# A change to a kernel

A Trainium2 kernel in raw Bass. Each change is traced through the code before it is run; then its result is given, and at the end why.

## The inputs

From the reference program:

~~~python
D_MODEL = 1024
BATCH = 1
SEQ = 512
DEPTH = 4
CTX_LEN = 256
GRID_W = 64
N_MIXERS = 3
EPS = 1e-6
GDN_HEAD_DIM = 128
GDN_QK_HEADS = D_MODEL // GDN_HEAD_DIM
GDN_V_HEADS = 2 * GDN_QK_HEADS
GDN_KEY_DIM = GDN_QK_HEADS * GDN_HEAD_DIM
GDN_VAL_DIM = GDN_V_HEADS * GDN_HEAD_DIM
GDN_CONV_DIM = 2 * GDN_KEY_DIM + GDN_VAL_DIM
GDN_IN_DIM = GDN_CONV_DIM + GDN_VAL_DIM + 4 * GDN_V_HEADS
GDN_CONV_WIDTH = 4
GDN_CHUNK = 64
LRU_WIDTH = D_MODEL
LRU_BLOCKS = 8
LRU_BLOCK = LRU_WIDTH // LRU_BLOCKS
LRU_CONV_WIDTH = 4
LRU_C = 8.0
ATT_HEAD_DIM = 64
ATT_Q_HEADS = D_MODEL // ATT_HEAD_DIM
ATT_KV_HEADS = ATT_Q_HEADS // 4
ATT_GROUP = ATT_Q_HEADS // ATT_KV_HEADS
ATT_Q_DIM = ATT_Q_HEADS * ATT_HEAD_DIM
ATT_KV_DIM = ATT_KV_HEADS * ATT_HEAD_DIM
ATT_IN_DIM = 2 * ATT_Q_DIM + 2 * ATT_KV_DIM
ATT_WINDOW = 128
ATT_BLOCK = 128
ROPE_BASE = 10000.0
N_GDN_LAYERS = (DEPTH + 2) // 3
N_LRU_LAYERS = (DEPTH + 1) // 3
N_ATT_LAYERS = DEPTH // 3
~~~

The reference program's inputs, by name, type and shape:

~~~text
x: float32 [1, 512, 1024]
c: float32 [1, 1024]
ctx: float32 [1, 256, 1024]
c_ctx: float32 [1024]
ada_w: float32 [4, 1024, 3072]
ada_b: float32 [4, 3072]
norm_pre: float32 [4, 1024]
norm_post: float32 [4, 1024]
gdn_w_in: float32 [2, 1024, 6208]
gdn_conv_w: float32 [2, 4, 4096]
gdn_a_log: float32 [2, 2, 16]
gdn_dt_bias: float32 [2, 2, 16]
gdn_g_norm: float32 [2, 128]
gdn_w_out: float32 [2, 2048, 1024]
lru_w_in: float32 [1, 1024, 2048]
lru_conv_w: float32 [1, 4, 1024]
lru_conv_b: float32 [1, 1024]
lru_w_ra: float32 [1, 2, 8, 128, 128]
lru_b_ra: float32 [1, 2, 1024]
lru_w_ri: float32 [1, 2, 8, 128, 128]
lru_b_ri: float32 [1, 2, 1024]
lru_lam: float32 [1, 2, 1024]
lru_w_out: float32 [1, 1024, 1024]
att_w_in: float32 [1, 1024, 2560]
att_sinks: float32 [1, 16]
att_w_out: float32 [1, 1024, 1024]
~~~

## The kernel

This version passes the check below. Parts that the changes do not touch are left out, as marked.

~~~python
from contextlib import ExitStack
import numpy as np
import concourse.bass as bass
from concourse import mybir
F32 = mybir.dt.float32
U32 = mybir.dt.uint32
BF16 = mybir.dt.bfloat16
ACT = mybir.ActivationFunctionType
ALU = mybir.AluOpType
AX = mybir.AxisListType
ds = bass.ds
D = 1024
P = 128
KD = D // P
SEQ, CTX = 512, 256
T = CTX + SEQ
NT = T // P
CT = CTX // P
DEPTH = 4
EPS = 1e-6
PARTS = ((0, CTX), (CTX, T))
GH = 8
GIN = 6208
LEVELS = 7
LRU_N = 8
AKV, AGRP, AHD, WIN = 4, 4, 64, 128
ROPE_BASE, GRID_W = 10000.0, 64
LNEXP = "natural_log_exp_and_others"
BIG = 1e30
LAYERS_RUN = DEPTH
# ... lines 31 to 58 left out
CST_W = 7 * P + 2 * SEQ + 3 * P
MASK_W = 2 * LEVELS * P // 2
class Sig:
    def __init__(self, env, name, per=1, step=1, loops=1):
        if name not in env.counted:
            sem = env.ctx.enter_context(env.nc.semaphore(name))
            env.counted[name] = [sem, per * step]
            env.raised.append((sem, per * step))
        entry = env.counted[name]
        self.sem, self.base = entry
        self.per, self.step, self.n = per, step, 0
        entry[1] += loops * per * step
    def at(self, h, k=None):
        k = self.per if k is None else k
        return h * (self.per * self.step) + (self.base + k * self.step)
    def next(self, h):
        self.n = self.n % self.per + 1
        return self.at(h, self.n)
def hold(env, eng):
    eng.sem_inc(env.held, 1)
# ... lines 79 to 81 left out
    def __getattr__(self, name):
        return self[name]
def build(nc, a):
    ctx = ExitStack()
    with ctx:
# ... lines 87 to 89 left out
        sb = lambda n, s, d=F32: ctx.enter_context(nc.sbuf_tensor(n, s, d))
# ... lines 91 to 105 left out
        env.arena = sb("arena", [P, env.arena_w])
        env.ps = ctx.enter_context(nc.psum_tensor("ps", [P, 8, 512], F32))
# ... lines 108 to 112 left out
        env.held = ctx.enter_context(nc.semaphore("held"))
        env.bar = ctx.enter_context(nc.semaphore("phase_done"))
# ... lines 115 to 127 left out
        def run(kind, eng):
            if kind == "gpsimd":
                for sem, first in env.raised:
                    eng.sem_inc(sem, first)
            for n, ph in enumerate(phases):
                if kind in ph:
                    ph[kind](eng)
                if n + 1 < len(phases):
                    eng.drain().then_inc(env.bar, 1)
                    eng.wait_ge(env.bar, 5 * (n + 1))
        block = ctx.enter_context(nc.Block())
        @block.sync
        def _(sp):
            run("sync", sp)
        @block.tensor
        def _(pe):
            run("tensor", pe)
        @block.scalar
        def _(act):
            run("scalar", act)
        @block.vector
        def _(dve):
            run("vector", dve)
        @block.gpsimd
        def _(pool):
            run("gpsimd", pool)
# ... lines 154 to 169 left out
def flat(ap):
    return ap.rearrange("p a b -> p (a b)")
C_ROW, CCTX_ROW, PRE_ROW, POST_ROW, CB_ROW, BRA_ROW, BRI_ROW = 0, 8, 16, 48, 80, 88, 104
ADAB_ROW, LAM_ROW, GN_ROW = 0, 96, 112
# ... lines 174 to 214 left out
    def tensor(pe):
        pe.wait_ge(loaded.sem, loaded.at(0))
        for b in range(5):
            mm = pe.transpose(env.ps[:, b // 4, (b % 4) * P:(b % 4 + 1) * P], v.rows[:, b, :], env.ident)
        mm.then_inc(turned.sem, 1)
    def scalar(act):
        act.wait_ge(dve_s.sem, dve_s.at(0))
        c = env.vec[:, 0, 0:16]
        act.activation(c, c, ACT.Silu).then_inc(act_s.sem, 1)
        act.wait_ge(act_s.sem, act_s.next(0))
        act.copy(env.stat[:, 0, 0:16], c).then_inc(act_s.sem, 1)
    return dict(sync=sync, vector=vector, tensor=tensor, scalar=scalar)
def flat_dram(ap):
    n = len(ap.shape)
    names = "abcdefgh"[:n]
    if n == 1:
        return ap
    return ap.rearrange(" ".join(names) + " -> (" + " ".join(names) + ")")
ADA_CHUNKS = 3 * D // 512
ADA_ARENA = [("w", (ADA_CHUNKS, KD, 512)), ("cc", (KD, 32)), ("part", (2, 512)), ("sel", (2,)), ("rows", (5, P))]
def ada_load(env, sp, v, wsem, layer, c):
    src = env.a["ada_w"].rearrange("l (k p) n -> l p k n", p=P)
    sp.dma_start(v.w[:, c], src[layer, :, :, c * 512:(c + 1) * 512].rearrange("o p k n -> (o p) k n")).then_inc(wsem[c].sem, 16)
def ada_phase(env):
    NCH = ADA_CHUNKS
# ... lines 240 to 247 left out
    def sync(sp):
        with sp.Fori(0, DEPTH - 1) as h:
            for c in range(NCH):
                sp.wait_ge(used.sem, used.at(h, c + 1))
                hold(env, sp)
                ada_load(env, sp, v, wsem, ds(h + 1, 1), c)
# ... lines 254 to 273 left out
    def scalar(act):
        with act.Fori(0, DEPTH) as h:
            for c in range(NCH):
                act.wait_ge(used.sem, used.at(h, c + 1))
                act.wait_ge(summed.sem, summed.at(h, c + 1 - 2))
                act.copy(v.part[:, c % 2], env.ps[:, c % 2, :]).then_inc(kept.sem, 1)
                act.wait_ge(kept.sem, kept.next(h))
# ... lines 281 to 306 left out
def norm_phase(env, l):
# ... lines 308 to 314 left out
    def scalar(act):
        for t in range(NT):
            act.activation(v.junk[:, t % 2], env.x[:, t], ACT.Square, accum_out=env.stat[:, 0, t:t + 1]).then_inc(sq.sem, 1)
            act.wait_ge(sq.sem, sq.next(0))
        act.wait_ge(dv.sem, dv.at(0, 1))
        act.activation(std, var, ACT.Sqrt).then_inc(sq.sem, 1)
        act.wait_ge(sq.sem, sq.next(0))
        for k in range(KD):
            act.wait_ge(tr.sem, tr.at(0, 2 * k + 2))
            act.activation(env.hT[:, k, CTX:T], env.ps[:, 2 * (k % 2) + 1, :], ACT.Identity,
                           bias=env.mod[:, l, k, 0:1], scale=env.amul[:, l, k, 0:1]).then_inc(ev_l.sem, 1)
            act.wait_ge(ev_l.sem, ev_l.next(0))
    def vector(dve):
# ... lines 328 to 333 left out
        for t in range(NT):
            dve.tensor_scalar(v.xn[:, t], env.x[:, t], env.stat[:, 3, t:t + 1], None, ALU.mult).then_inc(dv.sem, 1)
            dve.wait_ge(dv.sem, dv.next(0))
        for k in range(KD):
# ... lines 338 to 341 left out
    def tensor(pe):
        pe.wait_ge(dv.sem, dv.at(0))
        for k in range(KD):
            for s, (t0, t1) in enumerate(((0, CT), (CT, NT))):
                if k >= 2:
                    pe.wait_ge((ev_c, ev_l)[s].sem, (ev_c, ev_l)[s].at(0, k - 1))
                for t in range(t0, t1):
                    mm = pe.transpose(env.ps[:, 2 * (k % 2) + s, (t - t0) * P:(t - t0 + 1) * P],
                                      v.xn[:, t, k * P:(k + 1) * P], env.ident)
                mm.then_inc(tr.sem, 1)
    return dict(scalar=scalar, vector=vector, tensor=tensor)
def project(pe, env, slot, banks):
    for b, (t0, t1) in zip(banks, PARTS):
        for k in range(KD):
            mm = pe.matmul(env.ps[:, b, 0:t1 - t0], env.W[:, slot, k, :], env.hT[:, k, t0:t1],
                           start=(k == 0), stop=(k == KD - 1))
    return mm
def ones_sum(pe, env, src, banks):
    for b, (t0, t1) in zip(banks, PARTS):
        mm = pe.matmul(env.ps[:, b, 0:t1 - t0], env.ones, src[:, t0:t1], start=True, stop=True)
    return mm
PADW = T + 6
PAD_AT = (2, 4 + CTX)
CONVW = T + 2
def conv(dve, acc, pad, w, sig, h):
    dve.tensor_scalar(acc[:, 0:CONVW], pad[:, 0:CONVW], w(0), None, ALU.mult).then_inc(sig.sem, 1)
    dve.wait_ge(sig.sem, sig.next(h))
    for j in range(1, 4):
        dve.scalar_tensor_tensor(acc[:, 0:CONVW], pad[:, j:j + CONVW], w(j), acc[:, 0:CONVW],
                                 ALU.mult, ALU.add).then_inc(sig.sem, 1)
        dve.wait_ge(sig.sem, sig.next(h))
class Seq:
    def __init__(self, env, name, keys, step=1, inner=None):
        if name not in env.counted:
            sem = env.ctx.enter_context(env.nc.semaphore(name))
            env.counted[name] = [sem, step]
            env.raised.append((sem, step))
        entry = env.counted[name]
        self.name, self.keys = name, list(keys)
        self.sem, self.base, self.step, self.n = entry[0], entry[1], step, 0
        self.place = {key: i for i, key in enumerate(self.keys)}
        self.units = {key[0] for key in self.keys} if inner is None else set(inner)
        entry[1] += step * len(self.keys)
    def at(self, *key):
        if key not in self.place:
            assert key[0] not in self.units, (self.name, key)
            return self.base
        return self.base + self.step * (self.place[key] + 1)
    def up(self, *key):
        assert self.keys[self.n] == key, (self.name, self.keys[self.n], key)
        self.n += 1
        return self.sem, self.step
GU = 2 * GH
POS = 20
FILL = (8, 7, 3, 6, 4, 4, 5, 6, 2, 6, 4, 4, 5, 6, 2, 2, 6, 4, 2, 99)
AFTER = {"x": 12, "G": 16, "k": 16, "t": 16}
SPLIT = {2: (0, 6, 8), 4: (0, 3, 5, 7, 8), 6: (0, 2, 4, 5, 6, 7, 8)}
COST = {"E": (0.4, 0.52, 0.52, 0.52), "0": (1,) * 8, "1": (2,) * 8, "G": (0.52,) * 3, "t": (0.26,) * 3, "k": (0.26,) * 3}
def fill_plan():
    plan, done, uses, before, last_in = {}, {}, [], {}, {}
    for n in range(-2, GU + 1):
        unit, tile = 0 <= n + 1 < GU, n < 2 * GH - 2
        steps, bank = [], 6
        def add(use, b, lo=0, hi=None):
            cost = COST[use[0]] if use[0] in COST else COST[use[1]] if use[0] in "XVZ" else ((1,), (2,))[int(use[1])]
            hi = len(cost) if hi is None else hi
            if lo == 0:
                before[n, use] = (b, last_in.get(b))
                last_in[b] = (n, use)
            steps.extend((use, i, len(cost), cost[i]) for i in range(lo, hi))
        order = [f"E{i}" for i in range(4)] * unit + ["X0", "X1"] * tile + ["o0", "o1"] * (0 <= n - 1 < GU)
        order += ["V0", "V1"] * unit + ["x0", "x1"] * tile + ["Z0"] * unit
        for use in order:
            add(use, bank)
            bank = 13 - bank
        small = ["G0", "G1"] * tile + ["k0", "k1"] * (tile and n % 2) + ["t0", "t1"] * unit
        for i, use in enumerate(small):
            if unit:
                add("Z1", bank, *SPLIT[len(small)][i:i + 2])
                add(use, 13 - bank)
            else:
                add(use, bank)
                bank = 13 - bank
        spent, goal, at = 0.0, 0.0, 0
        for p in range(POS):
            goal += FILL[p]
            here = []
            while at < len(steps) and spent < goal and p >= AFTER.get(steps[at][0][0], 0):
                here.append(steps[at][:3])
                spent += steps[at][3]
                at += 1
            plan[n, p] = here
            done[n, p] = [use for use, i, k in here if i == k - 1]
            uses += [(n, use) for use in done[n, p]]
        assert at == len(steps)
    return plan, done, uses, before
def gdn_phase(env, l, j):
    a = env.a
    w_in = a["gdn_w_in"][j]
    NEG, KDEC, DCH = range(3)
    v = carve(env, [("pad", (2, PADW)), ("acc", (2, CONVW)), ("q", (T,)), ("k", (T,)), ("kS", (T,)), ("sq", (T,)),
                    ("vtok", (NT, P)), ("ktok", (NT, P)), ("sz", (2, T)), ("KK", (NT, P)), ("QK", (NT, P)),
                    ("OT", (2, T)), ("S", (2, P)), ("R", (2, P)), ("V", (2, P)), ("VK", (2, P)), ("offneg", (P,)),
                    ("NAT", (NT, P), 2), ("MF", (NT, P), 2), ("MT", (NT, P), 2), ("QKD", (NT, P), 4),
                    ("Xb", (NT, P), 2), ("NATb", (NT, P), 2), ("Mb", (NT, P), 2), ("MTb", (NT, P), 2),
                    ("EL", (T,)), ("ER", (T,)), ("capb", (2, P)), ("table", (3 * NT * 2, 16))])
    NAT, MF, MT, Xb, NATb, Mb, MTb = v.NAT, v.MF, v.MT, v.Xb, v.NATb, v.Mb, v.MTb
    QKD = [[v.QKD[2 * u + d] for d in range(2)] for u in range(2)]
    qdw = env.W[:, 3:6].rearrange("p a b c -> p (a b c)").rearrange("p (i c n) -> p i c n", i=4, c=NT)
    QD = [[qdw[:, 2 * u + d] for d in range(2)] for u in range(2)]
    plan, done, uses, before = fill_plan()
    U = range(GU)
    SLOTS = range(-2, GU + 1)
    TILES = range(-2, 2 * GH - 2)
    BOTH = range(2)
    seq = lambda name, keys, step=1: Seq(env, "gdn_" + name, keys, step)
    t_w = seq("t_w", [("w",)], 16)
    t_ld = seq("t_ld", [(k,) for k in ("dt0", "dt1", "al0", "al1")], 16)
    t_set = seq("t_set", [(k,) for k in ("sgn", "neg", "zero", "wpad", "r1", "r0f", "r0b", "pad", "xb0", "xb1", "el", "er", "off",
                                         "capf", "capb", "hot0", "hot1")])
    t_pad = seq("t_pad", [("w",)])
    t_mm = seq("t_mm", [(k,) for k in ("rows", "turn", "total")])
    t_dve = seq("t_dve", [(k,) for k in ("z0", "z1", "abs", "pos", "sp", "g", "gcf", "gcb", "lnb", "ngc", "tok0", "tok1",
                                         "kd0", "kd1", "kt0", "kt1", "neg")])
    t_act = seq("t_act", [(k,) for k in ("al", "e1", "l1", "eg", "neg0", "neg1", "kdec", "dch0", "dch1")])
    t_row = seq("t_row", [(d, k) for d in BOTH for k in range(4)], 16)
    wx = seq("w_x", [(n,) for n in TILES], 16)
    wv = seq("w_v", [(m,) for m in U], 16)
    wz = seq("w_z", [(m,) for m in U], 16)
    el = seq("el", [(m, i) for m in U for i in range(4)], 16)
    eg = seq("eg", [(m, d) for m in U for d in BOTH], 16)
    st = seq("st", [(m,) for m in U], 16)
    ad = Seq(env, "gdn_fill_done", uses, inner=range(GU - 2))
    aev = Seq(env, "gdn_fill_kept", uses, inner=range(GU - 2))
    natd = seq("nat", [(m, d) for m in U for d in BOTH])
    natb = seq("natb", [(m, d) for m in U for d in BOTH])
    nati = seq("nati", [(m, d) for m in U for d in BOTH])
    minit = seq("minit", [(m, d, k) for m in U for d in BOTH for k in "mt"])
    inx = seq("inx", [(m, lv, d) for m in U for lv in range(LEVELS) for d in BOTH])
# ... lines 481 to 509 left out
    ZC, KC_, QC, VC = 4096, 1024, 0, 2048
    BW = [1, 0] + list(range(NT - 1, CT - 1, -1))
    def chunk(d, s):
        return s if d == 0 else BW[s]
# ... lines 514 to 517 left out
    def half_cols(t, s, par):
        return t.rearrange("p c (b two s) -> p c b two s", two=2, s=s)[:, :, :, par, :]
    def sc_col(kind, c, m, d):
        return v.table[:, (kind * NT + c) * 2 + d, m:m + 1]
    def unit(d, c):
        return env.ps[:, 2 * d + c // 3, (c % 3) * P:(c % 3 + 1) * P]
    def both_banks(d):
        return env.ps[:, 2 * d:2 * d + 2, 0:384]
    def halves(t):
        return t.rearrange("p (i c) n -> p i (c n)", i=2)
    def cols(c):
        return slice(c * P, (c + 1) * P)
    def padcols(c):
        o = PAD_AT[0] + c * P if c < CT else PAD_AT[1] + (c - CT) * P
        return slice(o, o + P)
    tab = v.table.rearrange("p (k c d) n -> p k c d n", k=3, c=NT)
    R0, R1, R2, R3, R4, R5 = (flat(t) for t in (MF[0], MF[1], MT[0], MT[1], NAT[0], NAT[1]))
    tokT = QKD[0][0]
    hot = QKD[0][1]
    sgn, dtc, alc = (env.stat[:, 6, i:i + 1] for i in range(3))
    wraw, wpad = env.W[:, 3, :, 0:64], env.W[:, 4]
    def sync(sp):
        wk = w_in.rearrange("(k p) n -> p k n", p=P)
        def load_x(n):
            h = (n + 2) // 2
            c = (KC_ if n % 2 == 0 else QC) + h * P
            sp.dma_start(env.W[:, 0], wk[:, :, c:c + P]).then_inc(*wx.up(n))
        def load_v(m):
            sp.dma_start(env.W[:, 1], wk[:, :, VC + m * P:VC + (m + 1) * P]).then_inc(*wv.up(m))
        def load_z(m):
            sp.dma_start(env.W[:, 2], wk[:, :, ZC + m * P:ZC + (m + 1) * P]).then_inc(*wz.up(m))
        def load_el(m):
            for d in BOTH:
                sp.dma_start(v.EL[32 * d + 1:32 * d + 3], a["rows"][d, m, 1:3]).then_inc(*el.up(m, 2 * d))
                sp.dma_start(v.ER[32 * d:32 * d + 1], a["rows"][d, m, 0:1]).then_inc(*el.up(m, 2 * d + 1))
        sp.dma_start(wraw, wk[:, :, GIN - 64:GIN]).then_inc(*t_w.up("w"))
        load_x(-2)
        load_v(0)
        load_z(0)
        sp.wait_ge(t_set.sem, t_set.at("zero"))
        column = lambda t, d: a[t][j, d:d + 1].rearrange("o n -> n o")
        for d in BOTH:
            sp.dma_start(dtc[32 * d:32 * d + 16], column("gdn_dt_bias", d)).then_inc(*t_ld.up(f"dt{d}"))
        for d in BOTH:
            sp.dma_start(alc[32 * d:32 * d + 16], column("gdn_a_log", d)).then_inc(*t_ld.up(f"al{d}"))
        sp.wait_ge(t_dve.sem, t_dve.at("ngc"))
        sp.wait_ge(t_act.sem, t_act.at("eg"))
        for d in BOTH:
            for k, src in enumerate((R2[32 * d:32 * d + 16], R4[32 * d:32 * d + 16], R2[64 + 32 * d:64 + 32 * d + 16],
                                     R5[32 * d:32 * d + 16])):
                sp.dma_start(a["rows"][d, :, k], src).then_inc(*t_row.up(d, k))
        sp.wait_ge(t_row.sem, t_row.at(1, 3))
        sp.wait_ge(t_set.sem, t_set.at("er"))
        load_el(0)
        for n in SLOTS:
            m = n + 1
            if 0 <= m < GU:
                sp.wait_ge(ro.sem, ro.at(m - 2, NT - 1, 1))
                sp.wait_ge(qdd.sem, qdd.at(m - 1, 1))
                for d in BOTH:
                    sp.dma_start(flat(QD[m % 2][d]), a["rows"][d, m, 3].partition_broadcast(P)).then_inc(*eg.up(m, d))
            if 0 <= m and m + 1 < GU:
                sp.wait_ge(ad.sem, ad.at(n, "E3"))
                load_el(m + 1)
            if n + 1 in TILES:
                sp.wait_ge(ad.sem, ad.at(n, "X1"))
                load_x(n + 1)
            if n - 1 in U:
                sp.wait_ge(og.sem, og.at(n - 1, 1))
                sp.dma_start(a["scratch"][n - 1], v.OT[:, (n - 1) % 2]).then_inc(*st.up(n - 1))
# ... lines 588 to 593 left out
    def tensor(pe):
        ps = env.ps
        pe.wait_ge(t_pad.sem, t_pad.at("w"))
        project(pe, env, 4, (0, 1)).then_inc(*t_mm.up("rows"))
        pe.wait_ge(t_dve.sem, t_dve.at("lnb"))
        for c in range(NT):
            mm = pe.transpose(ps[:, 2 + c // 4, cols(c % 4)], R2[:, cols(c)], env.ident)
        mm.then_inc(*t_mm.up("turn"))
        pe.wait_ge(t_dve.sem, t_dve.at("tok1"))
        pe.wait_ge(t_set.sem, t_set.at("hot1"))
        for d in BOTH:
            mm = pe.matmul(ps[:, 4 + d, 0:NT * 16], hot[:, d], tokT[:, :, 32 * d:32 * d + 16], start=True, stop=True)
        mm.then_inc(*t_mm.up("total"))
        pe.wait_ge(t_act.sem, t_act.at("dch1"))
        pe.wait_ge(t_dve.sem, t_dve.at("neg"))
        def fill(n, use, i, steps):
            m, part = n + 1, int(use[1])
            b, prev = before[n, use]
            t0, t1 = PARTS[part % 2]
            if i == 0 and prev:
                pe.wait_ge(aev.sem, aev.at(*prev))
            if use[0] == "E":
                d, half = part // 2, part % 2
                if i == 0:
                    pe.wait_ge(el.sem, el.at(m, 3))
                    mm = pe.matmul(ps[:, b, 0:384], env.identb[:], v.capb[:, d].unsqueeze(1).broadcast_to([P, 3, P]),
                                   start=True, stop=True, skip_group_check=True)
                else:
                    c = 3 * half + i - 1
                    mm = pe.matmul(ps[:, b, cols(i - 1)], v.EL[32 * d:32 * d + 3, cols(c)], v.ER[32 * d:32 * d + 3, cols(c)],
                                   start=False, stop=True, skip_group_check=True)
            elif use[0] in "XVZ":
                slot = "XVZ".index(use[0])
                if i == 0 and part == 0:
                    sig, key = ((wx, n), (wv, m), (wz, m))[slot]
                    pe.wait_ge(sig.sem, sig.at(key))
                mm = pe.matmul(ps[:, b, 0:t1 - t0], env.W[:, slot, i, :], env.hT[:, i, t0:t1], start=(i == 0), stop=(i == KD - 1))
            elif use[0] in "ox":
                if use[0] == "o":
# ... lines 633 to 651 left out
        def levels(m, p):
# ... lines 653 to 686 left out
            elif p in (15, 18):
                for d in BOTH:
# ... lines 689 to 694 left out
                    for c in range(NT):
                        pe.matmul(unit(d, c), NAT[d][:, c], MF[d][:, c], start=True, stop=False)
                        mm = pe.matmul(unit(d, c), env.identb[:], env.identb[:], start=False, stop=True)
                    mm.then_inc(*rf.up(m, "r0" if p == 15 else "r1", d))
            else:
                for d in BOTH:
# ... lines 701 to 711 left out
        def scan(m, p):
            s = p // 3 if p != 1 else 0
            for d in BOTH:
                c = chunk(d, s)
                if p % 3 == 0:
                    pe.wait_ge(rue.sem, rue.at(m, s - 1, d, "o"))
                    pe.wait_ge(ksd.sem, ksd.at(m // 2))
                    pe.matmul(ps[:, 4 + d, 0:P], v.kS[:, cols(c)], v.S[:, d], start=True, stop=True).then_inc(*rks.up(m, s, d))
                elif p % 3 == 1:
                    if s == 0:
# ... lines 722 to 748 left out
    def scalar(act):
        ps = env.ps
# ... lines 751 to 753 left out
        act.activation(alc, alc, ACT.Exp).then_inc(*t_act.up("al"))
        act.wait_ge(t_dve.sem, t_dve.at("abs"))
        act.activation(R1, R1, ACT.Exp, scale=-1.0).then_inc(*t_act.up("e1"))
        act.wait_ge(t_act.sem, t_act.at("e1"))
        act.activation(R1, R1, ACT.Ln, bias=env.epsc[:, 3:4]).then_inc(*t_act.up("l1"))
        act.wait_ge(t_dve.sem, t_dve.at("gcb"))
        act.activation(R5[0:64], R2[0:64], ACT.Exp).then_inc(*t_act.up("eg"))
        act.wait_ge(t_dve.sem, t_dve.at("tok1"))
        for d in BOTH:
            act.activation(tab[:, NEG, :, d], tokT[:, :, 32 * d:32 * d + 16], ACT.Exp).then_inc(*t_act.up(f"neg{d}"))
        act.wait_ge(t_dve.sem, t_dve.at("kt1"))
        act.activation(tab[:, KDEC], tab[:, KDEC], ACT.Exp).then_inc(*t_act.up("kdec"))
# ... lines 766 to 769 left out
        def keep(n, use):
# ... lines 771 to 777 left out
            if use[0] == "E":
                d, half = part // 2, part % 2
                act.wait_ge(ro.sem, ro.at(m - 2, NT - 1, d))
                act.activation(QKD[m % 2][d][:, 3 * half:3 * half + 3], three, ACT.Exp).then_inc(*aev.up(n, use))
            elif use[0] == "X":
                act.wait_ge(convx.sem, convx.at(n - 1, 3))
                act.copy(v.pad[:, 0, padded], src).then_inc(*aev.up(n, use))
            elif use[0] == "V":
                act.wait_ge(convv.sem, convv.at(m - 1, 3))
                act.wait_ge(ad.sem, ad.at(n - 1, "t1"))
                act.copy(v.pad[:, 1, padded], src).then_inc(*aev.up(n, use))
            elif use[0] == "Z":
                act.wait_ge(og.sem, og.at(m - 2, 1))
                act.activation(v.sz[:, m % 2, t0:t1], src, ACT.Silu).then_inc(*aev.up(n, use))
            elif use[0] == "G":
                if n % 2 == 0:
# ... lines 794 to 803 left out
            else:
                sc, e = (1.0 / P, 0) if use[0] == "o" else (1.0, 0) if n % 2 == 0 else (float(P), 1)
                act.activation(v.sq[:, t0:t1], src, ACT.Ln, scale=sc, bias=env.epsc[:, e:e + 1]).then_inc(*aev.up(n, use))
                if part == 1:
                    act.wait_ge(aev.sem, aev.at(n, use))
                    done_sig = ors.up(n - 1) if use[0] == "o" else xrs.up(n)
                    act.activation(v.sq, v.sq, ACT.Exp, scale=-0.5).then_inc(*done_sig)
        def levels(m, p):
            for d in BOTH:
# ... lines 813 to 821 left out
                elif p == 14:
                    act.wait_ge(inm.sem, inm.at(m, LEVELS - 1, d, "m"))
                    act.copy(MF[d], Mb[d]).then_inc(*m0f.up(m, d))
                elif p in (15, 18):
                    i = 0 if p == 15 else 1
                    act.wait_ge(rf.sem, rf.at(m, "r0" if p == 15 else "r1", d))
                    act.copy(halves(Xb[d]), both_banks(d)).then_inc(*rev.up(m, i, d))
                elif p == 17:
                    act.wait_ge(m1.sem, m1.at(m, "t", d))
                    act.copy(MTb[d], MT[d]).then_inc(*mtb.up(m, d))
        def values(m, s):
            for d in BOTH:
                c = chunk(d, s)
                act.wait_ge(rv.sem, rv.at(m, s, d))
                if s < NT - 1:
                    act.activation(v.VK[:, d], ps[:, 4 + d, P:2 * P], ACT.Copy,
                                   scale=sc_col(KDEC, c, m, d)).then_inc(*rve.up(m, s, d, "k"))
                act.copy(v.V[:, d], ps[:, 4 + d, P:2 * P]).then_inc(*rve.up(m, s, d, "v"))
        def silu_x(n):
            h = (n + 2) // 2
            act.wait_ge(convx.sem, convx.at(n, 3))
            act.wait_ge(ad.sem, ad.at(n - 1, "G1"))
            if n % 2 == 0:
                act.wait_ge(ad.sem, ad.at(n - 1, "k1"))
                act.wait_ge(ksd.sem, ksd.at(h - 1))
            else:
                act.wait_ge(qdd.sem, qdd.at(n, 1))
            for i, (t0, t1) in enumerate(PARTS):
                act.activation((v.k if n % 2 == 0 else v.q)[:, t0:t1], v.acc[:, 0, t0 + 2 * i:t1 + 2 * i],
                               ACT.Silu).then_inc(*sx.up(n, i))
        def silu_v(m):
            act.wait_ge(convv.sem, convv.at(m, 3))
            for i, (t0, t1) in enumerate(PARTS):
                act.activation(v.pad[:, 1, PAD_AT[i]:PAD_AT[i] + t1 - t0], v.acc[:, 1, t0 + 2 * i:t1 + 2 * i],
                               ACT.Silu).then_inc(*sv.up(m, i))
# ... lines 857 to 874 left out
    def vector(dve):
        ps = env.ps
        dve.memset(sgn, 1.0).then_inc(*t_set.up("sgn"))
        dve.wait_ge(t_set.sem, t_set.at("sgn"))
        dve.memset(sgn[64:P], -1.0).then_inc(*t_set.up("neg"))
        dve.memset(env.stat[:, 6, 1:3], 0.0).then_inc(*t_set.up("zero"))
        dve.memset(wpad, 0.0).then_inc(*t_set.up("wpad"))
        dve.wait_ge(t_set.sem, t_set.at("wpad"))
        dve.wait_ge(t_w.sem, t_w.at("w"))
        dve.tensor_copy(wpad.rearrange("p k (g x) -> p k g x", g=4)[:, :, :, 0:16],
                        wraw.rearrange("p k (g x) -> p k g x", g=4)).then_inc(*t_pad.up("w"))
        dve.memset(R3[0:64], 1.0).then_inc(*t_set.up("r1"))
        dve.wait_ge(t_set.sem, t_set.at("r1"))
        dve.memset(R3[0:32].rearrange("p (c n) -> p c n", n=P)[:, :, 0:1], 0.0).then_inc(*t_set.up("r0f"))
        dve.memset(R3[32:64].rearrange("p (c n) -> p c n", n=P)[:, :, P - 1:P], 0.0).then_inc(*t_set.up("r0b"))
        dve.memset(v.pad, 0.0).then_inc(*t_set.up("pad"))
        dve.memset(Xb[0], 0.0).then_inc(*t_set.up("xb0"))
        dve.memset(Xb[1], 0.0).then_inc(*t_set.up("xb1"))
        dve.memset(v.EL, 1.0).then_inc(*t_set.up("el"))
        dve.memset(v.ER, 1.0).then_inc(*t_set.up("er"))
        dve.tensor_scalar(v.offneg, env.ident, -1.0, None, ALU.add).then_inc(*t_set.up("off"))
        dve.tensor_copy(v.capb[:, 0], env.cap_f).then_inc(*t_set.up("capf"))
        dve.tensor_copy(v.capb[:, 1], env.cap_b).then_inc(*t_set.up("capb"))
        dve.tensor_copy(hot[:, 0], env.ident[:, P - 1:P].broadcast_to([P, P])).then_inc(*t_set.up("hot0"))
        dve.tensor_copy(hot[:, 1], env.ident[:, 0:1].broadcast_to([P, P])).then_inc(*t_set.up("hot1"))
        dve.wait_ge(t_mm.sem, t_mm.at("rows"))
        dve.wait_ge(t_ld.sem, t_ld.at("al1"))
        for i, (t0, t1) in enumerate(PARTS):
            dve.tensor_scalar(R0[:, t0:t1], ps[:, i, 0:t1 - t0], sgn, dtc, ALU.mult, ALU.add).then_inc(*t_dve.up(f"z{i}"))
        dve.wait_ge(t_dve.sem, t_dve.at("z1"))
        dve.scalar_tensor_tensor(R1, R0, -1.0, R0, ALU.mult, ALU.max).then_inc(*t_dve.up("abs"))
        dve.wait_ge(t_dve.sem, t_dve.at("abs"))
        dve.tensor_scalar(R0, R0, 0.0, None, ALU.max).then_inc(*t_dve.up("pos"))
        dve.wait_ge(t_dve.sem, t_dve.at("pos"))
        dve.wait_ge(t_act.sem, t_act.at("l1"))
        dve.tensor_tensor(R0, R0, R1, ALU.add).then_inc(*t_dve.up("sp"))
        dve.wait_ge(t_dve.sem, t_dve.at("sp"))
        dve.tensor_scalar(R0, R0, alc, -1.0, ALU.mult, ALU.mult).then_inc(*t_dve.up("g"))
        dve.wait_ge(t_dve.sem, t_dve.at("g"))
        dve.wait_ge(t_set.sem, t_set.at("r0b"))
        dve.tensor_tensor_scan(R2[0:32], R3[0:32], R0[0:32], 0.0, ALU.mult, ALU.add).then_inc(*t_dve.up("gcf"))
        dve.tensor_tensor_scan(R2[32:64][:, ::-1], R3[32:64][:, ::-1], R0[32:64][:, ::-1], 0.0,
                               ALU.mult, ALU.add).then_inc(*t_dve.up("gcb"))
        dve.tensor_copy(R2[64:P], R0[64:P]).then_inc(*t_dve.up("lnb"))
        dve.wait_ge(t_dve.sem, t_dve.at("lnb"))
        dve.tensor_scalar(R4[0:64], R2[0:64], -1.0, None, ALU.mult).then_inc(*t_dve.up("ngc"))
        dve.wait_ge(t_mm.sem, t_mm.at("turn"))
        dve.tensor_copy(tokT[:, 0:4], ps[:, 2, :].rearrange("p (c n) -> p c n", n=P)).then_inc(*t_dve.up("tok0"))
        dve.tensor_copy(tokT[:, 4:6], ps[:, 3, 0:2 * P].rearrange("p (c n) -> p c n", n=P)).then_inc(*t_dve.up("tok1"))
        dve.wait_ge(t_dve.sem, t_dve.at("tok1"))
        for d in BOTH:
            dve.tensor_tensor(tab[:, KDEC, :, d], tokT[:, :, 64 + 32 * d:80 + 32 * d], tokT[:, :, 32 * d:32 * d + 16],
                              ALU.subtract).then_inc(*t_dve.up(f"kd{d}"))
        dve.wait_ge(t_mm.sem, t_mm.at("total"))
        dve.wait_ge(t_dve.sem, t_dve.at("kd1"))
# ... lines 930 to 932 left out
        dve.wait_ge(t_act.sem, t_act.at("dch1"))
        dve.tensor_scalar(tab[:, NEG], tab[:, NEG], -1.0, None, ALU.mult).then_inc(*t_dve.up("neg"))
        dve.wait_ge(t_dve.sem, t_dve.at("neg"))
        convt = env.vec[:, 2 + j, :].rearrange("p (w t) -> p w t", w=4)
        def conv(i, tile, sig, key):
            col = lambda w: convt[:, w, tile:tile + 1]
            acc, pad = v.acc[:, i], v.pad[:, i]
            dve.tensor_scalar(acc[:, 0:CONVW], pad[:, 0:CONVW], col(0), None, ALU.mult).then_inc(*sig.up(key, 0))
            for w in range(1, 4):
                dve.wait_ge(sig.sem, sig.at(key, w - 1))
                dve.scalar_tensor_tensor(acc[:, 0:CONVW], pad[:, w:w + CONVW], col(w), acc[:, 0:CONVW],
                                         ALU.mult, ALU.add).then_inc(*sig.up(key, w))
        def levels(m, p):
            if p == 1:
                for d in BOTH:
                    dve.wait_ge(kkn.sem, kkn.at(m // 2))
                    dve.wait_ge(aev.sem, aev.at(m - 1, ("E1", "E3")[d]))
                    dve.tensor_tensor(NAT[d], v.KK, QKD[m % 2][d], ALU.mult).then_inc(*natd.up(m, d))
            elif p < 15:
                lv = (p - 2) // 2
                s = 1 << lv
                for d in BOTH:
# ... lines 955 to 963 left out
                    hold(env, dve)
                    dve.copy_predicated(half_cols(Mb[d], s, d), wide(env.m4[:, d, lv]), src_m).then_inc(*inm.up(m, lv, d, "m"))
                    hold(env, dve)
                    dve.copy_predicated(half_cols(MTb[d], s, 1 - d), wide(env.m4[:, 1 - d, lv]), src_t).then_inc(*inm.up(m, lv, d, "t"))
            elif p == 16:
                for d in BOTH:
                    dve.wait_ge(rf.sem, rf.at(m, "c", d))
                    dve.tensor_tensor(halves(MF[d]), halves(MF[d]), both_banks(d), ALU.add).then_inc(*m1.up(m, "f", d))
            elif p == 17:
                for d in BOTH:
                    dve.wait_ge(rf.sem, rf.at(m, "ct", d))
                    dve.wait_ge(rv.sem, rv.at(m - 1, NT - 1, d))
                    dve.tensor_tensor(halves(MT[d]), halves(MTb[d]), both_banks(d), ALU.add).then_inc(*m1.up(m, "t", d))
            elif p == 19:
                for d in BOTH:
                    dve.wait_ge(rf.sem, rf.at(m, "c2", d))
                    dve.tensor_tensor(halves(MT[d]), halves(MT[d]), both_banks(d), ALU.add).then_inc(*mtf.up(m, d))
                for d in BOTH:
                    dve.wait_ge(aev.sem, aev.at(m - 1 if m % 2 == 0 else m - 2, "G1"))
                    dve.tensor_tensor(QKD[m % 2][d], QKD[m % 2][d], v.QK, ALU.mult).then_inc(*qkd.up(m, d))
        def scan(m, p):
            s = p // 3
# ... lines 986 to 1005 left out
        def finish(m):
            ot = v.OT[:, m % 2]
            dve.wait_ge(ors.sem, ors.at(m))
            dve.scalar_tensor_tensor(ot, ot, env.vec[:, 1, GN_ROW + j:GN_ROW + j + 1], v.sq,
                                     ALU.mult, ALU.mult).then_inc(*og.up(m, 0))
            dve.wait_ge(og.sem, og.at(m, 0))
            dve.wait_ge(aev.sem, aev.at(m - 1, "Z1"))
            dve.tensor_tensor(ot, ot, v.sz[:, m % 2], ALU.mult).then_inc(*og.up(m, 1))
# ... lines 1014 to 1038 left out
    def gpsimd(pool):
        pool.wait_ge(t_set.sem, t_set.at("hot1"))
        pool.wait_ge(t_dve.sem, t_dve.at("neg"))
        idb = env.ident.unsqueeze(1).broadcast_to([P, NT, P])
        for n in SLOTS:
            m = n + 1
            if m in U:
                for d in BOTH:
                    pool.wait_ge(rf.sem, rf.at(m - 1, "c2", d))
                    pool.tensor_copy(Mb[d], idb).then_inc(*minit.up(m, d, "m"))
                    pool.tensor_copy(MTb[d], idb).then_inc(*minit.up(m, d, "t"))
                for d in BOTH:
                    pool.wait_ge(natb.sem, natb.at(m, d))
                    pool.tensor_tensor(NAT[d], NAT[d], idb, ALU.subtract).then_inc(*nati.up(m, d))
            if n in TILES:
                t = v.k if n % 2 == 0 else v.q
# ... lines 1055 to 1072 left out
def lru_phase(env, l):
# ... lines 1074 to 1078 left out
    S = lambda n, per=1, step=1: Sig(env, "lru_" + n, per, step, LRU_N)
# ... lines 1080 to 1101 left out
        def load(i, h):
            if i < 2:
                sp.dma_start(env.W[:, i], w_in[:, :, ds(h * P + (U0 if i == 0 else 0), P)]).then_inc(w_ld[i].sem, 16)
            else:
                for d in range(2):
                    for g in range(2):
                        sp.dma_start(v.gw[:, 2 * d + g], gw[g][ds(h, 1), d].rearrange("o c e -> (o c) e")).then_inc(w_ld[2].sem, 16)
        def store(h):
            sp.wait_ge(og.sem, og.at(h))
            sp.dma_start(a["scratch"][ds(h, 1)].rearrange("o p t -> (o p) t"), v.gt).then_inc(st.sem, 16)
# ... lines 1112 to 1139 left out
        ps = env.ps
# ... lines 1141 to 1269 left out
def att_phase(env, l):
    a = env.a
    j = 0
    SC = AHD ** -0.5
# ... lines 1274 to 1277 left out
    S = lambda n, per=1, step=1: Sig(env, "att_" + n, per, step, AKV)
# ... lines 1279 to 1289 left out
    NU = AGRP * NT
# ... lines 1291 to 1306 left out
    QC, KC, VC, ZC = 0, 1024, 1280, 1536
    units = [(r, t) for t in range(NT) for r in range(AGRP)]
    wide = [n for n, (r, t) in enumerate(units) if CT < t < NT - 1]
    def window(t):
        if t < CT:
            return None
        return max(t - 1, CT), min(t + 1, NT - 1)
    def blocks(t):
        w = window(t)
        return list(range(CT)) + (list(range(w[0], w[1] + 1)) if w else [])
    def rowlen(n):
        return len(blocks(units[n][1])) * P
    def flat_ps(b, n):
        return env.ps[:, b:b + 2, :].rearrange("p a b -> p (a b)")[:, 0:n]
    def sync(sp):
        sp.dma_start(v.sk, flat_dram(a["att_sinks"][j]).partition_broadcast(P)).then_inc(skl.sem, 16)
        def load(i, h):
            if i < 2:
                for u in range(2):
                    sp.dma_start(env.W[:, 2 * i + u], w_in[:, :, ds(h * 256 + (ZC, QC)[i] + u * P, P)]).then_inc(w_ld[i].sem, 16)
            elif i == 2:
                for u in range(2):
                    sp.dma_start(v.wk[:, :, u * AHD:(u + 1) * AHD], w_in[:, :, ds(h * AHD + KC, AHD)]).then_inc(w_ld[i].sem, 16)
            else:
                sp.dma_start(v.wv, w_in[:, :, ds(h * AHD + VC, AHD)]).then_inc(w_ld[i].sem, 16)
        def store(h):
            sp.wait_ge(og.sem, og.at(h))
            sp.dma_start(a["scratch"].rearrange("(g u) p t -> g p u t", u=2)[ds(h, 1)].rearrange("o p u t -> (o p) u t"),
                         v.gt).then_inc(st.sem, 16)
# ... lines 1336 to 1346 left out
        ps = env.ps
# ... lines 1348 to 1404 left out
            def transposes(n):
                pe.wait_ge(ex.sem, ex.at(h, n + 1))
                if n >= 1:
                    pe.wait_ge(te.sem, te.at(h, n))
                    if n - 1 in wide:
                        pe.wait_ge(te2.sem, te2.at(h, wide.index(n - 1) + 1))
                for i in range(len(blocks(units[n][1]))):
                    mm = pe.transpose(ps[:, 4 + i // 4, (i % 4) * P:(i % 4 + 1) * P], v.s[:, n % 2, i * P:(i + 1) * P], env.ident)
                mm.then_inc(tp.sem, 1)
            def values(n):
                r, t = units[n]
                pe.wait_ge(te.sem, te.at(h, n + 1))
                if n in wide:
                    pe.wait_ge(te2.sem, te2.at(h, wide.index(n) + 1))
                if r == 0 and t >= 2:
                    pe.wait_ge(og.sem, og.at(h, t - 1))
                bl = blocks(t)
                for i, kt in enumerate(bl):
                    mm = pe.matmul(ps[:, 6 + t % 2, r * AHD:(r + 1) * AHD], v.pt[:, n % 2, i * P:(i + 1) * P], v.vt[:, kt, :],
                                   start=(i == 0), stop=(i == len(bl) - 1))
                mm.then_inc(pv.sem, 1)
            def turn(t):
                pe.wait_ge(nrm.sem, nrm.at(h, t + 1))
                for i in range(2):
                    mm = pe.transpose(ps[:, 6 + t % 2, 256 + i * P:256 + (i + 1) * P], v.on[:, t % 2, i * P:(i + 1) * P], env.ident)
                mm.then_inc(tn.sem, 1)
# ... lines 1431 to 1443 left out
        ps = env.ps
# ... lines 1445 to 1477 left out
            def keep(n):
                w = min(rowlen(n), 512)
                act.wait_ge(tp.sem, tp.at(h, n + 1))
                act.wait_ge(pv.sem, pv.at(h, n - 1))
                act.copy(v.pt[:, n % 2, 0:w], ps[:, 4, 0:w]).then_inc(te.sem, 1)
                act.wait_ge(te.sem, te.next(h))
# ... lines 1484 to 1489 left out
        ps = env.ps
# ... lines 1491 to 1515 left out
            def keep_rest(n):
                dve.wait_ge(tp.sem, tp.at(h, n + 1))
                dve.wait_ge(pv.sem, pv.at(h, n - 1))
                dve.tensor_copy(v.pt[:, n % 2, 512:640], ps[:, 5, 0:P]).then_inc(te2.sem, 1)
                dve.wait_ge(te2.sem, te2.next(h))
# ... lines 1521 to 1533 left out
            def gate(t):
                dve.wait_ge(tn.sem, tn.at(h, t + 1))
                if t == 0:
                    dve.wait_ge(st.sem, st.at(h, 0))
                    dve.wait_ge(zev.sem, zev.at(h))
                c = slice(t * P, (t + 1) * P)
                dve.tensor_tensor(v.gt[:, :, c], ps[:, 6 + t % 2, 256:512].rearrange("p (i n) -> p i n", i=2),
                                  v.sz[:, :, c], ALU.mult).then_inc(og.sem, 1)
                dve.wait_ge(og.sem, og.next(h))
# ... lines 1543 to 1553 left out
    def gpsimd(pool):
        pool.wait_ge(skl.sem, skl.at(0))
        with pool.Fori(0, AKV) as h:
# ... lines 1557 to 1561 left out
            for n, (src, need) in enumerate(((v.q[:, 0], 2), (v.q[:, 1], 4), (v.k, 6))):
                pool.wait_ge(qev.sem, qev.at(h, need))
                pool.wait_ge(perm.sem, perm.at(h, n + 1))
                pool.tensor_tensor(src[:, CTX:T], src[:, CTX:T], env.cos, ALU.mult).then_inc(rcos.sem, 1)
                pool.wait_ge(rcos.sem, rcos.next(h))
    return dict(sync=sync, tensor=tensor, scalar=scalar, vector=vector, gpsimd=gpsimd)
def out_phase(env, l):
    a = env.a
    name = ("gdn", "lru", "att", "gdn")[l]
    KC = 16 if name == "gdn" else 8
# ... lines 1572 to 1579 left out
    NGRP = KC // 4
# ... lines 1581 to 1588 left out
    def sync(sp):
        for k in range(KC):
            sp.dma_start(v.g[:, k], a["scratch"][k]).then_inc(ld[k // 4].sem, 16)
            sp.dma_start(v.w[:, k], w_out[:, k]).then_inc(ld[k // 4].sem, 16)
    def bank(t):
        return 2 * ((t - CT) if t >= CT else t)
    def tensor(pe):
        ps = env.ps
# ... lines 1597 to 1657 left out
    def gpsimd(pool):
        for n, t in enumerate(tiles):
            pool.wait_ge(std.sem, std.at(0, 5 * n + 5))
            pool.tensor_tensor(env.x[:, t], env.x[:, t], yt[:, n % 2], ALU.add).then_inc(xad.sem, 1)
            pool.wait_ge(xad.sem, xad.next(0))
    return dict(sync=sync, tensor=tensor, scalar=scalar, vector=vector, gpsimd=gpsimd)
def store_phase(env):
    out_s = Sig(env, "stored", 1, 16)
    def sync(sp):
        sp.dma_start(env.a["out"].rearrange("o (t p) d -> p (o t) d", p=P), env.x[:, CT:NT, :]).then_inc(out_s.sem, 16)
        sp.wait_ge(out_s.sem, out_s.at(0))
    return dict(sync=sync)
_INS = ["x", "c", "ctx", "c_ctx", "ada_w", "ada_b", "norm_pre", "norm_post", "gdn_w_in", "gdn_conv_w", "gdn_a_log",
        "gdn_dt_bias", "gdn_g_norm", "gdn_w_out", "lru_w_in", "lru_conv_w", "lru_conv_b", "lru_w_ra", "lru_b_ra",
        "lru_w_ri", "lru_b_ri", "lru_lam", "lru_w_out", "att_w_in", "att_sinks", "att_w_out"]
def kernel(**inputs):
    import concourse.bacc as _bacc
    from concourse.bass_utils import run_bass_kernel_spmd as _run
    nc = _bacc.Bacc("TRN2", target_bir_lowering=False, num_devices=1)
    cst, mask = shape_constants()
    arrays, aps = {}, {}
    for name in _INS:
        arrays[f"in_{name}"] = np.ascontiguousarray(inputs[name])
        aps[name] = nc.dram_tensor(f"in_{name}", arrays[f"in_{name}"].shape, F32, kind="ExternalInput").ap()
    for name, arr, dt in (("cst", cst, F32), ("mask", mask, U32)):
        arrays[f"in_{name}"] = arr
        aps[name] = nc.dram_tensor(f"in_{name}", arr.shape, dt, kind="ExternalInput").ap()
    aps["rows"] = nc.dram_tensor("decay_rows", (2, 16, 4, T), F32).ap()
    aps["scratch"] = nc.dram_tensor("gated", (16, P, T), F32).ap()
    aps["out"] = nc.dram_tensor("out_0", (1, SEQ, D), F32, kind="ExternalOutput").ap()
    build(nc, aps)
    return _run(nc, [arrays], core_ids=[0]).results[0]["out_0"]
~~~

## The check

Each version is built for the chip and then run in the instruction-level simulator with its race detector on. The run must end, and the outputs must be finite and agree with the reference within bounds. A version can fail by a data race, a semaphore race, a deadlock, NaN or inf, wrong values, a read of memory that it has not written, or a refusal by the build. The simulator fills memory that was never written with NaN and refuses most reads of bytes that still belong to an earlier tile.

## Change 1, to the kernel above

~~~diff
--- before.py
+++ after.py
@@ -396,7 +396,7 @@
 FILL = (8, 7, 3, 6, 4, 4, 5, 6, 2, 6, 4, 4, 5, 6, 2, 2, 6, 4, 2, 99)
 AFTER = {"x": 12, "G": 16, "k": 16, "t": 16}
 SPLIT = {2: (0, 6, 8), 4: (0, 3, 5, 7, 8), 6: (0, 2, 4, 5, 6, 7, 8)}
-COST = {"E": (0.4, 0.52, 0.52, 0.52), "0": (1,) * 8, "1": (2,) * 8, "G": (0.52,) * 3, "t": (0.26,) * 3, "k": (0.26,) * 3}
+COST = {"E": (0.5, 0.15, 0.15, 0.15), "0": (1,) * 8, "1": (2,) * 8, "G": (0.52,) * 3, "t": (0.26,) * 3, "k": (0.26,) * 3}
 def fill_plan():
     plan, done, uses, before, last_in = {}, {}, [], {}, {}
     for n in range(-2, GU + 1):
@@ -444,7 +444,7 @@
                     ("OT", (2, T)), ("S", (2, P)), ("R", (2, P)), ("V", (2, P)), ("VK", (2, P)), ("offneg", (P,)),
                     ("NAT", (NT, P), 2), ("MF", (NT, P), 2), ("MT", (NT, P), 2), ("QKD", (NT, P), 4),
                     ("Xb", (NT, P), 2), ("NATb", (NT, P), 2), ("Mb", (NT, P), 2), ("MTb", (NT, P), 2),
-                    ("EL", (T,)), ("ER", (T,)), ("capb", (2, P)), ("table", (3 * NT * 2, 16))])
+                    ("ELb", (T,)), ("ERb", (T,)), ("capb", (2, P)), ("table", (3 * NT * 2, 16))])
     NAT, MF, MT, Xb, NATb, Mb, MTb = v.NAT, v.MF, v.MT, v.Xb, v.NATb, v.Mb, v.MTb
     QKD = [[v.QKD[2 * u + d] for d in range(2)] for u in range(2)]
     qdw = env.W[:, 3:6].rearrange("p a b c -> p (a b c)").rearrange("p (i c n) -> p i c n", i=4, c=NT)
@@ -457,18 +457,18 @@
     seq = lambda name, keys, step=1: Seq(env, "gdn_" + name, keys, step)
     t_w = seq("t_w", [("w",)], 16)
     t_ld = seq("t_ld", [(k,) for k in ("dt0", "dt1", "al0", "al1")], 16)
-    t_set = seq("t_set", [(k,) for k in ("sgn", "neg", "zero", "wpad", "r1", "r0f", "r0b", "pad", "xb0", "xb1", "el", "er", "off",
+    t_set = seq("t_set", [(k,) for k in ("sgn", "neg", "zero", "wpad", "r1", "r0f", "r0b", "pad", "xb0", "xb1", "el", "er", "erm0", "erm1", "off",
                                          "capf", "capb", "hot0", "hot1")])
     t_pad = seq("t_pad", [("w",)])
     t_mm = seq("t_mm", [(k,) for k in ("rows", "turn", "total")])
-    t_dve = seq("t_dve", [(k,) for k in ("z0", "z1", "abs", "pos", "sp", "g", "gcf", "gcb", "lnb", "ngc", "tok0", "tok1",
+    t_dve = seq("t_dve", [(k,) for k in ("z0", "z1", "abs", "pos", "sp", "g", "gcf", "gcb", "lnb", "hi", "r1", "mid", "r2", "low", "tok0", "tok1",
                                          "kd0", "kd1", "kt0", "kt1", "neg")])
     t_act = seq("t_act", [(k,) for k in ("al", "e1", "l1", "eg", "neg0", "neg1", "kdec", "dch0", "dch1")])
-    t_row = seq("t_row", [(d, k) for d in BOTH for k in range(4)], 16)
+    t_row = seq("t_row", [(d, k) for d in BOTH for k in range(7)], 16)
     wx = seq("w_x", [(n,) for n in TILES], 16)
     wv = seq("w_v", [(m,) for m in U], 16)
     wz = seq("w_z", [(m,) for m in U], 16)
-    el = seq("el", [(m, i) for m in U for i in range(4)], 16)
+    el = seq("el", [(m, i) for m in U for i in range(6)], 16)
     eg = seq("eg", [(m, d) for m in U for d in BOTH], 16)
     st = seq("st", [(m,) for m in U], 16)
     ad = Seq(env, "gdn_fill_done", uses, inner=range(GU - 2))
@@ -533,6 +533,7 @@
     tab = v.table.rearrange("p (k c d) n -> p k c d n", k=3, c=NT)
     R0, R1, R2, R3, R4, R5 = (flat(t) for t in (MF[0], MF[1], MT[0], MT[1], NAT[0], NAT[1]))
     tokT = QKD[0][0]
+    parts = [flat(t) for t in (Mb[0], Mb[1], MTb[0])]
     hot = QKD[0][1]
     sgn, dtc, alc = (env.stat[:, 6, i:i + 1] for i in range(3))
     wraw, wpad = env.W[:, 3, :, 0:64], env.W[:, 4]
@@ -548,8 +549,9 @@
             sp.dma_start(env.W[:, 2], wk[:, :, ZC + m * P:ZC + (m + 1) * P]).then_inc(*wz.up(m))
         def load_el(m):
             for d in BOTH:
-                sp.dma_start(v.EL[32 * d + 1:32 * d + 3], a["rows"][d, m, 1:3]).then_inc(*el.up(m, 2 * d))
-                sp.dma_start(v.ER[32 * d:32 * d + 1], a["rows"][d, m, 0:1]).then_inc(*el.up(m, 2 * d + 1))
+                sp.dma_start(v.ELb[32 * d:32 * d + 3], a["split"][d, m, 0:3]).then_inc(*el.up(m, 3 * d))
+                sp.dma_start(v.ELb[32 * d + 6:32 * d + 9], a["split"][d, m, 3:6]).then_inc(*el.up(m, 3 * d + 1))
+                sp.dma_start(v.ERb[32 * d + 3:32 * d + 6], a["split"][d, m, 0:3]).then_inc(*el.up(m, 3 * d + 2))
         sp.dma_start(wraw, wk[:, :, GIN - 64:GIN]).then_inc(*t_w.up("w"))
         load_x(-2)
         load_v(0)
@@ -560,14 +562,15 @@
             sp.dma_start(dtc[32 * d:32 * d + 16], column("gdn_dt_bias", d)).then_inc(*t_ld.up(f"dt{d}"))
         for d in BOTH:
             sp.dma_start(alc[32 * d:32 * d + 16], column("gdn_a_log", d)).then_inc(*t_ld.up(f"al{d}"))
-        sp.wait_ge(t_dve.sem, t_dve.at("ngc"))
+        sp.wait_ge(t_dve.sem, t_dve.at("low"))
         sp.wait_ge(t_act.sem, t_act.at("eg"))
         for d in BOTH:
-            for k, src in enumerate((R2[32 * d:32 * d + 16], R4[32 * d:32 * d + 16], R2[64 + 32 * d:64 + 32 * d + 16],
-                                     R5[32 * d:32 * d + 16])):
-                sp.dma_start(a["rows"][d, :, k], src).then_inc(*t_row.up(d, k))
-        sp.wait_ge(t_row.sem, t_row.at(1, 3))
-        sp.wait_ge(t_set.sem, t_set.at("er"))
+            for k in range(6):
+                o = 32 * d + 64 * (k // 3)
+                sp.dma_start(a["split"][d, :, k], parts[k % 3][o:o + 16]).then_inc(*t_row.up(d, k))
+            sp.dma_start(a["rows"][d], R5[32 * d:32 * d + 16]).then_inc(*t_row.up(d, 6))
+        sp.wait_ge(t_row.sem, t_row.at(1, 6))
+        sp.wait_ge(t_set.sem, t_set.at("erm1"))
         load_el(0)
         for n in SLOTS:
             m = n + 1
@@ -575,7 +578,7 @@
                 sp.wait_ge(ro.sem, ro.at(m - 2, NT - 1, 1))
                 sp.wait_ge(qdd.sem, qdd.at(m - 1, 1))
                 for d in BOTH:
-                    sp.dma_start(flat(QD[m % 2][d]), a["rows"][d, m, 3].partition_broadcast(P)).then_inc(*eg.up(m, d))
+                    sp.dma_start(flat(QD[m % 2][d]), a["rows"][d, m].partition_broadcast(P)).then_inc(*eg.up(m, d))
             if 0 <= m and m + 1 < GU:
                 sp.wait_ge(ad.sem, ad.at(n, "E3"))
                 load_el(m + 1)
@@ -615,12 +618,12 @@
             if use[0] == "E":
                 d, half = part // 2, part % 2
                 if i == 0:
-                    pe.wait_ge(el.sem, el.at(m, 3))
+                    pe.wait_ge(el.sem, el.at(m, 5))
                     mm = pe.matmul(ps[:, b, 0:384], env.identb[:], v.capb[:, d].unsqueeze(1).broadcast_to([P, 3, P]),
                                    start=True, stop=True, skip_group_check=True)
                 else:
                     c = 3 * half + i - 1
-                    mm = pe.matmul(ps[:, b, cols(i - 1)], v.EL[32 * d:32 * d + 3, cols(c)], v.ER[32 * d:32 * d + 3, cols(c)],
+                    mm = pe.matmul(ps[:, b, cols(i - 1)], v.ELb[32 * d:32 * d + 9, cols(c)], v.ERb[32 * d:32 * d + 9, cols(c)],
                                    start=False, stop=True, skip_group_check=True)
             elif use[0] in "XVZ":
                 slot = "XVZ".index(use[0])
@@ -890,8 +893,11 @@
         dve.memset(v.pad, 0.0).then_inc(*t_set.up("pad"))
         dve.memset(Xb[0], 0.0).then_inc(*t_set.up("xb0"))
         dve.memset(Xb[1], 0.0).then_inc(*t_set.up("xb1"))
-        dve.memset(v.EL, 1.0).then_inc(*t_set.up("el"))
-        dve.memset(v.ER, 1.0).then_inc(*t_set.up("er"))
+        dve.memset(v.ELb, 1.0).then_inc(*t_set.up("el"))
+        dve.memset(v.ERb, 1.0).then_inc(*t_set.up("er"))
+        dve.wait_ge(t_set.sem, t_set.at("er"))
+        for d in BOTH:
+            dve.memset(v.ERb[32 * d:32 * d + 3], -1.0).then_inc(*t_set.up(f"erm{d}"))
         dve.tensor_scalar(v.offneg, env.ident, -1.0, None, ALU.add).then_inc(*t_set.up("off"))
         dve.tensor_copy(v.capb[:, 0], env.cap_f).then_inc(*t_set.up("capf"))
         dve.tensor_copy(v.capb[:, 1], env.cap_b).then_inc(*t_set.up("capb"))
@@ -917,7 +923,15 @@
                                ALU.mult, ALU.add).then_inc(*t_dve.up("gcb"))
         dve.tensor_copy(R2[64:P], R0[64:P]).then_inc(*t_dve.up("lnb"))
         dve.wait_ge(t_dve.sem, t_dve.at("lnb"))
-        dve.tensor_scalar(R4[0:64], R2[0:64], -1.0, None, ALU.mult).then_inc(*t_dve.up("ngc"))
+        dve.tensor_copy(parts[0], R2).then_inc(*t_dve.up("hi"))
+        dve.wait_ge(t_dve.sem, t_dve.at("hi"))
+        dve.tensor_tensor(R4, R2, parts[0], ALU.subtract).then_inc(*t_dve.up("r1"))
+        dve.wait_ge(t_dve.sem, t_dve.at("r1"))
+        dve.tensor_copy(parts[1], R4).then_inc(*t_dve.up("mid"))
+        dve.wait_ge(t_dve.sem, t_dve.at("mid"))
+        dve.tensor_tensor(R4, R4, parts[1], ALU.subtract).then_inc(*t_dve.up("r2"))
+        dve.wait_ge(t_dve.sem, t_dve.at("r2"))
+        dve.tensor_copy(parts[2], R4).then_inc(*t_dve.up("low"))
         dve.wait_ge(t_mm.sem, t_mm.at("turn"))
         dve.tensor_copy(tokT[:, 0:4], ps[:, 2, :].rearrange("p (c n) -> p c n", n=P)).then_inc(*t_dve.up("tok0"))
         dve.tensor_copy(tokT[:, 4:6], ps[:, 3, 0:2 * P].rearrange("p (c n) -> p c n", n=P)).then_inc(*t_dve.up("tok1"))
@@ -1682,7 +1696,8 @@
     for name, arr, dt in (("cst", cst, F32), ("mask", mask, U32)):
         arrays[f"in_{name}"] = arr
         aps[name] = nc.dram_tensor(f"in_{name}", arr.shape, dt, kind="ExternalInput").ap()
-    aps["rows"] = nc.dram_tensor("decay_rows", (2, 16, 4, T), F32).ap()
+    aps["rows"] = nc.dram_tensor("decay_rows", (2, 16, T), F32).ap()
+    aps["split"] = nc.dram_tensor("decay_split", (2, 16, 6, T), BF16).ap()
     aps["scratch"] = nc.dram_tensor("gated", (16, P, T), F32).ap()
     aps["out"] = nc.dram_tensor("out_0", (1, SEQ, D), F32, kind="ExternalOutput").ap()
     build(nc, aps)
~~~

### Trace

1. The diff, hunk by hunk.
 - `COST["E"]` goes from (0.4, 0.52, 0.52, 0.52) to (0.5, 0.15, 0.15, 0.15).
 - `carve`: `EL`, `ER` become `ELb`, `ERb`, each `(T,)`.
 - `t_set` gains `erm0`, `erm1`. `t_dve` loses `ngc` and gains `hi, r1, mid, r2, low`. `t_row` goes from 4 to 7 keys per d, `el` from 4 to 6 per m.
 - `parts` is a new alias of `Mb[0]`, `Mb[1]`, `MTb[0]`.
 - `load_el` issues six DMAs from `a["split"]`.
 - The row stores go from `parts` to `split` (12 DMAs) and from `R5` to `rows` (2 DMAs). The waits move to `low`, `(1, 6)` and `erm1`.
 - The QD broadcast reads `a["rows"][d, m]`.
 - The E matmul contracts 9 rows instead of 3 and waits `el.at(m, 5)`.
 - Vector: memsets of `ELb`, `ERb` and of -1 rows, then a five-instruction split.
 - DRAM: `rows` becomes (2,16,T) F32 and `split` is (2,16,6,T) BF16.

2. Cost. Each E use drops from 1.96 to 0.95, so later uses move to earlier positions. Can `assert at == len(steps)` fail? `FILL` ends in 99 and the `AFTER` limits are at most 16, so position 19 takes the rest. `before` is set in the order of `add`, which has no cost in it, so the bank alternation and the `aev` predecessors are unchanged. First trip n = -2: `unit` is false, there is no E, and the plan is the old one. Middle n = 4: p = 0 has goal 8 and now takes 3.8 of E plus X0 steps at cost 1. PE still takes uses in one order, and each waits for the previous use of its bank. The call sites in the consumers are partly left out, so no cycle can be shown or excluded by line. Nothing printed makes an earlier use wait on a later one.

3. Names and dtypes. `carve` is left out. Is `ELb` bf16? `Mb`, `MTb`, `Xb`, `NATb` and `capb` carry the same suffix, and `capb` is paired with `identb`. The suffix fits bf16, and then `split` BF16 to `ELb` casts nothing. That matters because the Trainium skill's DMA page allows a casting DMA from GpSimd only. No printed line contradicts this.

4. Algebra. For d = 0, ELb rows 0..2 hold the hi, mid and low parts of gc, rows 3..5 hold 1, rows 6..8 hold the parts of lnb. ERb rows 0..2 hold -1, rows 3..5 the parts of gc, rows 6..8 hold 1. The sum is -gc[row] + gc[col] + lnb[row]. The old one was 1·gc[col] + (-gc[row])·1 + lnb[row]·1: equal. Three bf16 parts hold about 24 bits, so precision is kept. The source offsets are `o = 32 * d + 64 * (k // 3)`: for d=1, k=5 it is 96, the lnb rows of direction 1. Correct.

5. Operand legality. Matmul slices start at partition 0 or 32 with 9 rows. The -1 memsets start at 0 and 32. `[3, 768]` sources meet `[3, 768]` destinations in `load_el`; `[16, 768]` meets `split[d, :, k]`. `rows[d, m]` is one row of 768 for the broadcast. All shapes match.

6. Initialization. `R2` is written on 0:32, 32:64 and 64:128 before `lnb`, so `tensor_copy(parts[0], R2)` over 128 partitions reads only written bytes. `R4` is now written whole before it is read. ELb and ERb are memset whole; `erm` waits for `er`, and sync waits `erm1`, which follows `el` and `er` on DVE's counter. No unwritten read.

7. Vector order. Each stage waits for the previous: `hi`, `r1`, `mid`, `r2`. The in-place `R4` subtraction follows `mid`, which read R4. `low` reads R4 after `r2`. The counter order equals the key order in `t_dve`. Closed for the compute side.

8. Counts. `t_row`: 14 DMAs of 16, waited in full at `(1, 6)`, i.e. base + 224. `el`: six of 16 per m, waited at base + 96(m+1). The next `load_el` follows `ad.at(n, "E3")`, which follows `el.at(m, 5)`, so two groups never mix. At m = 15 no further load is issued. No semaphore race.

9. The new aliases. `parts` occupies `Mb[0]`, `Mb[1]`, `MTb[0]`. Who writes these first after the stores read them? In `gpsimd`: `pool.tensor_copy(Mb[d], idb)` and `pool.tensor_copy(MTb[d], idb)` at n = -1, m = 0. Readers: `sp.dma_start(a["split"][d, :, k], parts[k % 3][o:o + 16])`. What holds the Pool write until those twelve DMAs finish?
 - Pool starts with `t_set.at("hot1")` and `t_dve.at("neg")`. `neg` follows `low` and `dch1`, hence the split's writes. It does not follow the DMAs: no printed DVE or ACT set-up line waits on `t_row`.
 - At m = 0 the wait `rf.at(m - 1, "c2", d)` has key -1, outside the units, so `Seq.at` returns the base and it passes at once.
 - Sync alone waits `t_row.at(1, 6)`, and passes that on through `load_el(0)` and later through `load_x(-1)`.

10. Could slot -2, which Pool runs first, carry that order? Its body is left out in part. Its inputs are tile -2: `load_x(-2)` is issued before the row stores, so PE's `wx` wait for n = -2 says nothing about them. E, the first user of `el`, is in slot -1. `load_x(-1)`, the first load after `t_row`, feeds X of slot -1. So the printed tile-(-2) chain (X, conv, silu) reaches Pool without passing `t_row`. Pool then enters n = -1 and writes `Mb` before that slot's tile work.

11. Did the old sources need such a wait? They were R2 = `MT[0]`, R4 = `NAT[0]`, R5 = `NAT[1]`. `NAT` is first rewritten at p = 1 after `aev.at(m - 1, "E1")`, which follows PE's `el` wait and so `t_row`; `MT` is rewritten later still. Those were covered through `el`. `Mb` and `MTb` are rewritten by Pool before any E is required, so the old cover does not reach them. The finding: a DMA read and a Pool write of the same bytes with no printed order.

12. The remaining first users. `R5` to `rows` waits `eg` and is still covered by the E chain. The QD broadcast follows sync's wait on `t_row.at(1, 6)`. The `Mb[1]` and `MTb[0]` writes have the same gap as `Mb[0]`.

13. Weighing. The algebra, shapes, counts and initialization close. The one open fault is the reuse of `Mb`/`MTb` as DMA sources: Pool's identity copies wait for `neg` and slot -2, never for the stores. The Trainium skill's DMA page says only the full completion count shows a DMA has finished, and that count is awaited by sync alone. A long slot -2 might let the copies finish in practice, yet nothing orders them, and a hidden wait is the only escape. The forecast is a data race in the first gdn phase.

Verdict before the run: it fails with a data race (chance of passing: 20 in 100).

### Result

The version failed with a data race.

~~~text
RaceCondition: Single-core race (core 0)
WRITE(arena) without proper synchronization with prior op READ(arena) that updates gdn_t_row to 32, but this WRITE only waited on gdn_t_row >= 0. The prior op is SDMA packets on HWDGE queue of SP (qSPDynamicHW) engines 0,1,2,3,4,5,6,7,8,9,10,11,12,13,14,15 (#49 on engine 0).
Prior Instruction I-158 :  SP DMACopy wait:S[gdn_t_act]>=5 out=[dt.bfloat16@decay_split_set:[[4608, 16], [1, 768]]] in=[dt.bfloat16@arena_set+45360:[[60704, 16], [1, 768]]] queue=qSPDynamicHW mode=Copy oob_is_err=True cce_op=AluOpType.bypass single_packet=False ant_dge_precooked=True  update:S[gdn_t_row]+=16
Current Instruction I-35153 :  PL TensorCopy wait:S[gdn_rf]>=1 out=[dt.bfloat16@arena_set+45360:[[60704, 128], [1, 768]]] in=[dt.float32@cst_set:[[2304, 128], [0, 6], [1, 128]]]  update:S[gdn_minit]++1
~~~

## Trying a fix

Step 9 found this. The READ is I-158, the first split store (`k = 0`, `parts[0]`, alias `Mb[0]`), which takes `gdn_t_row` from 16 to 32. The WRITE is Pool's copy into `Mb[0]`, passing `gdn_rf` at base 1. Pool needs the full `t_row` count.

~~~diff
--- before.py
+++ after.py
@@ -1053,4 +1053,5 @@
     def gpsimd(pool):
         pool.wait_ge(t_set.sem, t_set.at("hot1"))
+        pool.wait_ge(t_row.sem, t_row.at(1, 6))
         pool.wait_ge(t_dve.sem, t_dve.at("neg"))
         idb = env.ident.unsqueeze(1).broadcast_to([P, NT, P])
~~~

The wait covers all fourteen stores, so the same line also closes the gap for `Mb[1]` and `MTb[0]`. Sync's row stores need only set-up work of DVE, ACT, PE and earlier loads, none waiting on Pool beyond its initial raises, so no cycle appears. No count or space changes. What remains is a second fault behind the first, in the new fill plan's left-out callers or the bf16 rows. Chance of passing: 88 in 100.

The patched version passed the check.

The pass confirms that the new Pool wait closes the reported race without a deadlock or a second fault; the patched version was not run on a chip. It cures the fault, with somewhat more order than needed: the wait also puts Pool's work in slot -2, which is left out in part, after the stores. The same wait just before the identity copies at `m = 0` would order those copies as well (not run). The try's claim that no set-up work before the stores waits on Pool also rests on ACT's left-out lines 751 to 753; the pass shows that no deadlock came of them.

## Why change 1 failed

The deciding rule, from the Trainium skill's page on DMA, is that the full completion count is what shows a DMA to have finished, so a compute engine's later write of the DMA's source is safe once it is ordered after that count, by its own wait or by one passed on to it; here nothing ordered Pool's copies after the stores. Before the change `Mb` and `MTb` were no source of the row stores, so Pool's copies needed no such wait. A chip could therefore store identity values as decay parts, though Pool's work in slot -2, left out in part, may delay the copies enough to hide it (not run).

The trace in hindsight. Step 9 decided it: a base-valued `rf` wait, a `neg` that does not follow the DMAs, and `t_row` awaited by sync. The message shows the missing `t_row` wait and the `rf` wait at its base; the parts about `neg` and about sync's wait rest on the printed code. A slip: step 10 says "`load_x(-1)`, the first load after `t_row`"; `load_el(0)`, six DMAs, comes right after `t_row.at(1, 6)`, as step 9 itself said. The conclusion stands. Step 10's chain into Pool rests on left-out lines, and step 3's bf16 reading on the name suffix; the message shows `Mb[0]` as bf16 and settles that for it. Step 11's contrast is right: `NAT` was covered through `el`. The patched version's pass shows, under this check, no second fault in what steps 2 to 8 examine.

To carry over. When DMA sources are staged in a buffer that later code reuses, find each compute engine's first rewrite of that buffer and check that it is ordered, directly or through other waits, after the DMA's full completion count, not merely after the instruction that filled the buffer; a first-trip wait that resolves to its base gives no order after the present phase's work.
